# A change to a kernel

A Trainium2 kernel in raw Bass. Each change is traced through the code before it is run; then its result is given, and at the end why.

## The inputs

From the reference program:

~~~python
D_MODEL = 1024
BATCH = 1
SEQ = 1024
DEPTH = 1
DEC_BATCH = 8
DEC_SEQ = 1
PAST_LEN = 8192
PAGE_SIZE = 128
N_MEM = 256
D_MIX = D_MODEL
D_CONV = D_MIX // 2
D_GLA = D_MIX - D_CONV
CONV_W = 31
GLA_HEADS = 4
GLA_DK = D_GLA // 2 // GLA_HEADS
GLA_DV = D_GLA // GLA_HEADS
GLA_RANK = 16
GLA_TAU = 16.0
GLA_CHUNK = 16
XA_HEADS = 4
XA_HD = D_MODEL // XA_HEADS
D_FF = 4 * D_MODEL
EPS = 1e-6
D_IN = 2 * D_CONV + 2 * GLA_HEADS * GLA_DK + GLA_HEADS * GLA_DV + D_GLA + GLA_RANK
kernel_name = 'hybrid_conformer_gla_xattn_decoder_step'
_drawn_inputs = setup_inputs
def setup_inputs(seed: int = 0) -> dict:
    key = jax.random.key(seed)
    ks = jax.random.split(key, 32)
    f32 = jnp.float32
    def nrm(k, shape, scale):
        return scale * jax.random.normal(k, shape, f32)
    return {
        'x_prompt': nrm(ks[0], (BATCH, SEQ, D_MODEL), 1.0),
        'x_sample': nrm(ks[1], (DEC_BATCH, DEC_SEQ, D_MODEL), 1.0),
        'cache_conv': nrm(ks[2], (DEPTH, DEC_BATCH, CONV_W - 1, D_CONV), 0.5),
        'state_gla': nrm(ks[3], (DEPTH, DEC_BATCH, GLA_HEADS, GLA_DK, GLA_DV), 1.0),
        'cache_mem_k': nrm(ks[4], (DEPTH, DEC_BATCH, N_MEM, XA_HEADS, XA_HD), 1.0),
        'cache_mem_v': nrm(ks[5], (DEPTH, DEC_BATCH, N_MEM, XA_HEADS, XA_HD), 1.0),
        'mem_prompt': nrm(ks[6], (BATCH, N_MEM, D_MODEL), 1.0),
        'norm_mix_g': 1.0 + nrm(ks[7], (DEPTH, D_MODEL), 0.02),
        'w_in': nrm(ks[8], (DEPTH, D_MODEL, D_IN), D_MODEL ** -0.5),
        'w_alpha': nrm(ks[9], (DEPTH, GLA_RANK, GLA_HEADS * GLA_DK), GLA_RANK ** -0.5),
        'b_alpha': nrm(ks[10], (DEPTH, GLA_HEADS * GLA_DK), 0.1),
        'w_dw': nrm(ks[11], (DEPTH, CONV_W, D_CONV), CONV_W ** -0.5),
        'b_dw': nrm(ks[12], (DEPTH, D_CONV), 0.02),
        'conv_ln_g': 1.0 + nrm(ks[13], (DEPTH, D_CONV), 0.02),
        'conv_ln_b': nrm(ks[14], (DEPTH, D_CONV), 0.02),
        'gla_norm_g': 1.0 + nrm(ks[15], (DEPTH, GLA_DV), 0.02),
        'w_out': nrm(ks[16], (DEPTH, D_MIX, D_MODEL), D_MIX ** -0.5),
        'norm_xa_g': 1.0 + nrm(ks[17], (DEPTH, D_MODEL), 0.02),
        'mem_norm_g': 1.0 + nrm(ks[18], (DEPTH, D_MODEL), 0.02),
        'w_xq': nrm(ks[19], (DEPTH, D_MODEL, D_MODEL), D_MODEL ** -0.5),
        'w_xk': nrm(ks[20], (DEPTH, D_MODEL, D_MODEL), D_MODEL ** -0.5),
        'w_xv': nrm(ks[21], (DEPTH, D_MODEL, D_MODEL), D_MODEL ** -0.5),
        'w_xo': nrm(ks[22], (DEPTH, D_MODEL, D_MODEL), D_MODEL ** -0.5),
        'norm_ffn_g': 1.0 + nrm(ks[23], (DEPTH, D_MODEL), 0.02),
        'w_up': nrm(ks[24], (DEPTH, D_MODEL, D_FF), D_MODEL ** -0.5),
        'w_down': nrm(ks[25], (DEPTH, D_FF, D_MODEL), D_FF ** -0.5),
        'final_g': 1.0 + nrm(ks[26], (D_MODEL,), 0.02),
    }
def setup_inputs(seed=0):
    import zlib
    import numpy as np
    out = dict(_drawn_inputs(seed))
    spreads = {}
    factors = {'b_dw': 3.599,
     'conv_ln_g': 5.849,
     'conv_ln_b': 7.665,
     'gla_norm_g': 6.857,
     'norm_xa_g': 8.0,
     'mem_norm_g': 2.897,
     'norm_ffn_g': 3.363,
     'final_g': 2.745}
    for name, (base, spread) in spreads.items():
        noise = np.random.default_rng([zlib.crc32(name.encode()), seed]).standard_normal(out[name].shape)
        drawn = base * np.exp(spread * noise) if base else spread * noise
        out[name] = __import__('jax').numpy.asarray(drawn.astype(out[name].dtype))
    for name, factor in factors.items():
        out[name] = (out[name] * factor).astype(out[name].dtype)
    return out
~~~

## The kernel

This version passes the check below. Parts that the changes do not touch are left out, as marked.

~~~python
from contextlib import ExitStack
import concourse.bass as bass
from concourse import mybir
F32 = mybir.dt.float32
F32R = mybir.dt.float32r
I8 = mybir.dt.int8
ALU = mybir.AluOpType
ACT = mybir.ActivationFunctionType
AX = mybir.AxisListType.X
P = 128
D = 1024
KT = D // P
SEQ = 1024
NS = 8
T = NS + SEQ
NB = 3
CB = T // NB
# ... lines 18 to 20 left out
CT = DC // P
CW = 31
H = 4
DK = 64
# ... lines 25 to 82 left out
def build(nc, a, o):
    names = ExitStack()
    with names:
        base = (nc.sbuf_base + 31) // 32 * 32
        def at(name, offset, shape, dt=F32):
# ... lines 88 to 91 left out
        a_op = at("a_op", 0, [P, KT, 2, T], F32R)
# ... lines 93 to 118 left out
        small = at("small", o2, [P, 192])
# ... lines 120 to 136 left out
        q_t = at("q_t", o_q, [P, 2, T])
# ... lines 138 to 160 left out
        q_strip = rstd[:, 0:2 * NS * 38].rearrange("p (a s w) -> p a s w", a=2, s=NS)
        qd_strip = at("qd_strip", CT * 2 * T * 4, [P, 2, NS, 38])
        o_strip = walpha_mask
        o_sample = small[:, 160:192]
        sample_norm = small[:, 80:112]
# ... lines 166 to 247 left out
        q_strip_zeroed = sem("q_strip_zeroed")
        q_strip_ready = sem("q_strip_ready")
        v_spilled = sem("v_spilled")
        v_broadcast = sem("v_broadcast")
        sample_kv = sem("sample_kv")
# ... lines 253 to 310 left out
        def round_cols(t3, r, par_):
            return t3[:, :, NS + 2 * C * r:NS + 2 * C * (r + 1)].rearrange("p (a b) n -> p a b n", b=2)[:, :, par_, :]
# ... lines 313 to 316 left out
        def pt_cols(h, part):
            return a_op[:, 2 * h:2 * h + 2, part, NS + 512:NS + 1024]
# ... lines 319 to 352 left out
        root = small[:, 0:6]
# ... lines 354 to 359 left out
        def _(sp):
# ... lines 361 to 381 left out
            for t in range(4, T_XO + 3):
# ... lines 383 to 397 left out
                if t == T_OUT + 2:
                    sp.wait_ge(v_spilled, 16)
                    wait_full(sp, ("unit", N_UNITS - 1, 1))
                    for pair in range(2):
                        for par_ in range(2):
                            h = 2 * pair + par_
                            sp.dma_start(vb[pair][DK * par_:DK * (par_ + 1), :].rearrange("p (s v) -> p s v", s=NS),
                                         v_spill[:, h * DV:(h + 1) * DV].unsqueeze(0).broadcast_to([DK, NS, DV])
# ... lines 406 to 459 left out
            assert (N_T - first) % 2 == 1
            load_w(N_T - 1, (N_T - 1) % 2)
            for b, (c0, w) in enumerate(END_BLOCKS):
                n = KT // 2 if b == 0 else 2
                for k in range(0, KT, n):
                    sp.wait_ge(y_ready, (KT * b + k + n) // 2)
                    sp.dma_start(o["y"][:, k:k + n, c0:c0 + w], x_res[:, k:k + n, c0:c0 + w]).then_inc(y_stored, 16)
            sp.wait_ge(y_stored, 16 * 10)
        @block.gpsimd
        def _(gp):
            n = 0
            def link(ins):
                nonlocal n
                n += 1
                ins.then_inc(pool_step, 1)
                gp.wait_ge(pool_step, n)
            link(gp.memset(ident[:, :], 0.0))
            link(gp.memset(ones[:, :], 1.0))
            link(gp.affine_select(out=ident[:, :], in_=ident[:, :], compare_op=ALU.not_equal, fill=1.0,
                                  base=0, pattern=[[-1, P]], channel_multiplier=1))
            gp.engine_nop().then_inc(consts_ready, 1)
            def masks():
                link(gp.memset(mask[:, :, :], 1))
                even, odd = even_odd(mask[:, 0, :], 1)
                link(gp.memset(odd, 0))
                link(gp.affine_select(out=even, in_=even, compare_op=ALU.is_equal, fill=0.0,
                                      base=0, pattern=[[-2, C // 2], [0, 1]], channel_multiplier=1))
                for l, s in enumerate(LEVELS):
                    even, odd = even_odd(mask[:, l + 1, :], s)
                    link(gp.memset(even, 0))
                    nb = C // (2 * s)
                    link(gp.affine_select(out=odd, in_=odd, compare_op=ALU.is_ge, fill=0.0,
                                          base=0, pattern=[[-2 * s, nb], [0, s]], channel_multiplier=1))
                    link(gp.affine_select(out=odd, in_=odd, compare_op=ALU.is_ge, fill=0.0,
                                          base=s if s == 1 else s - 1, pattern=[[2 * s, nb], [0, s]], channel_multiplier=-1))
                gp.engine_nop().then_inc(masks_ready, 1)
            def lo(t, slot):
                gp.wait_ge(w_high_done, t + 1)
                for k in (0, KT // 2):
                    part = slice(k, k + KT // 2)
                    src = raw(t)[:, part, :] if isinstance(t, int) else w_raw[:, slot, part, :]
                    gp.tensor_tensor(w_split[:, slot, 1, part, :], src,
                                     w_split[:, slot, 0, part, :].bitcast(F32), ALU.subtract).then_inc(w_low_done, 1)
            lo(0, 0)
            lo(1, 1)
            for p in range(T_OUT):
                lo(p + 2, p % 2)
                if p == PLACE["in", 1]:
                    masks()
                if p == PLACE["in", I_K]:
                    for b in range(2):
                        gp.wait_ge(mem_kv_stored[b], 64)
                    gp.memset(sc_t[:, :, :, :, :], 0.0).then_inc(scores_zeroed, 1)
            gp.wait_ge(ln_scale_ready, 1)
            gp.memset(q_strip[:, :, :, :], 0.0).then_inc(q_strip_zeroed, 1)
            gp.wait_ge(tile_done, T_OUT)
# ... lines 516 to 521 stand in the diff
                v3 = vb[pair][:, :].rearrange("p (s v) -> p s v", s=NS) if pair else vb[0].rearrange("p (s v) -> p s v", s=NS)
                gp.tensor_tensor(v3, v3, kb, ALU.mult).then_inc(sample_kv, 1)
            for m in range(CT):
                gp.wait_ge(operand_high, 16 + m + 1)
                gp.tensor_tensor(a_op[:, m, 1, :], conv_y[:, m, :], a_op[:, m, 0, :].bitcast(F32), ALU.subtract).then_inc(conv_low, 1)
            wait_full(gp, ("smp", 0))
            for pair in range(2):
                db = small[:, 16 + pair * NS:16 + (pair + 1) * NS].unsqueeze(2).broadcast_to([P, NS, DV])
                s3 = st_smp[:, pair, :].rearrange("p (s v) -> p s v", s=NS)
                gp.tensor_tensor(s3, s3, db, ALU.mult).then_inc(sample_kv, 1)
            for pair in range(2):
                gp.wait_ge(sample_kv, 3 + pair)
                gp.tensor_tensor(st_smp[:, pair, :], st_smp[:, pair, :], vb[pair][:, :] if pair else vb[0], ALU.add).then_inc(sample_state, 1)
            assert T_OUT % 2 == 1
            lo(T_OUT + 2, 1)
            with gp.Fori((T_OUT + 3) // 2, N_T // 2) as i:
                lo(i * 2, 0)
                lo(i * 2 + 1, 1)
            lo(N_T - 1, (N_T - 1) % 2)
        @block.scalar
        def _(act):
            n = 0
            def link(ins):
                nonlocal n
                n += 1
                ins.then_inc(scalar_step, 1)
                act.wait_ge(scalar_step, n)
            def w_high(t, slot, count=None):
                if isinstance(t, int) and t >= N_T:
                    return
                if isinstance(t, int):
                    n_loads = t // 4 + 1 if t < T_IN else t // 2 - 3
                    act.wait_ge(w_loaded[t % 4 if t < T_IN else slot], n_loads * 16)
                else:
                    act.wait_ge(w_loaded[slot], (count - 4) * 16 + 16)
                if not isinstance(t, int) or t >= 2:
                    act.wait_ge(tile_done, t - 1)
                src = raw(t) if isinstance(t, int) else w_raw[:, slot, :, :]
                act.activation(w_split[:, slot, 0, :, :], src, ACT.Copy).then_inc(w_high_done, 1)
            def norm(k, n_sums, width=None):
                blocks = [(b * CB, CB) for b in range(NB)] if width is None else [(0, width)]
                for j, (c0, w) in enumerate(blocks):
                    act.wait_ge(sums_ready, n_sums + j + 1)
                    act.activation(rstd[:, c0:c0 + w], M[j % 2][:, 0:w], ACT.Ln, bias=small[:, 128:129],
                                   scale=1.0 / D).then_inc(sums_read, 1)
                act.wait_ge(sums_read, n_sums + len(blocks))
                w = blocks[-1][0] + blocks[-1][1]
                act.activation(rstd[:, 0:w], rstd[:, 0:w], ACT.Exp, scale=-0.5).then_inc(rstd_ready, 1)
            def load_x(i):
                act.dma_start(x_in[:, 2 * i:2 * i + 2, :], a["x"][:, 2 * i:2 * i + 2, :]).then_inc(x_part[i], 16)
            act.wait_ge(params_loaded, 16)
            load_x(0)
            for k in range(KT):
                if k % 4 == 0:
                    act.wait_ge(m_part[k // 4], 16)
                if k == 4:
# ... lines 578 to 588 left out
            act.activation(m_rstd[:, :], M[0][:, 0:MEM], ACT.Ln, bias=small[:, 128:129], scale=1.0 / D).then_inc(sums_read, 1)
# ... lines 590 to 602 left out
            def x_high(k):
                act.wait_ge(x_normed, k + 1)
                act.activation(a_op[:, k, 0, :], x_in[:, k, :], ACT.Copy).then_inc(operand_high, 1)
# ... lines 606 to 623 left out
            def evict(i, b):
                act.wait_ge(tile_done if b == LAST_BLOCK else block_done, T_IN + i + 1 if b == LAST_BLOCK else 2 * i + b + 1)
                bank = PS[0][:, b, 0:CB]
                cols_ = slice(b * CB, (b + 1) * CB)
# ... lines 628 to 652 left out
                elif i < I_V:
                    act.activation(q_t[:, i - I_Q, cols_], bank, ACT.Copy, scale=DK ** -0.5).then_inc(signal, 1)
# ... lines 655 to 689 left out
            def q_copy(u):
# ... lines 691 to 699 left out
                for par_ in range(2):
                    rows = slice(DK * par_, DK * (par_ + 1))
                    dst = qz[pair][rows, :].rearrange("p (c a n s) -> p c a n s", c=NC_, a=2, s=s_)[:, :, par_, :, :]
                    src = even_odd(q_t[rows, pair, NS:T], s_)[0 if l == 0 else 1].rearrange("p (c n) s -> p c n s", c=NC_)
                    act.activation(dst, src, ACT.Copy).then_inc(q_copied, 1)
            def block_select(u):
                l, pair, s = unit(u)
                for g in range(2):
# ... lines 708 to 711 left out
                    for n_ in range(C // (2 * s)):
                        rows = slice(2 * s * n_, 2 * s * n_ + s)
                        ins = act.activation(dst[rows, :, n_, 1, :], src[rows, :, n_, :], ACT.Copy)
                        if n_ == C // (2 * s) - 1:
                            ins.then_inc(misc_free[b], 1)
                        else:
                            link(ins)
# ... lines 719 to 724 left out
            for i in range(N_IN):
                for b in range(NB):
# ... lines 727 to 739 left out
                    if (i, b) == (I_K + 1, 0):
# ... lines 741 to 743 left out
                        link(act.activation(lnz, la[:, :, :], ACT.Abs))
                    if (i, b) == (I_K + 1, 1):
                        link(act.activation(lnz, lnz, ACT.Exp, scale=-1.0))
                    if (i, b) == (I_K + 1, 2):
                        act.activation(lnz, lnz, ACT.Ln, bias=1.0).then_inc(softplus_ready, 1)
                    if (i, b) == (I_Q, 1):
# ... lines 750 to 752 left out
                        act.activation(small[:, 16:32].rearrange("p (a s) -> p a s", a=2), la[:, :, 0:NS],
# ... lines 754 to 769 left out
                    if (i, b) == (I_R + 3, 1):
                        act.activation(small[:, 130:131], small[:, 128:129], ACT.Ln)
                        act.wait_ge(var_ready, 1)
                        link(act.activation(cols(ln_sum), pcols(1), ACT.Ln, bias=small[:, 128:129], scale=1.0 / DC))
# ... lines 774 to 778 left out
            def conv_high(m):
                act.wait_ge(conv_silu, m + 1)
                act.activation(a_op[:, m, 0, :], conv_y[:, m, :], ACT.Copy).then_inc(operand_high, 1)
            def square_round(r):
                for par_ in range(2):
                    act.wait_ge(gla_products, 2 * r + par_ + 1)
                    act.activation(round_cols(sq_t, r, par_), go_bank[r % 2][par_].rearrange("p (a n) -> p a n", a=2),
                                   ACT.Square).then_inc(gla_square, 1)
            def log_round(r):
                for pair in range(2):
                    bank, b, _ = misc(("sum", r, pair))
                    wait_full(act, ("sum", r, pair))
                    act.activation(sc_t[:, pair, 2 * r:2 * r + 2, :, :], bank[:, :].rearrange("p (b c n) -> p c b n", b=2, n=C),
                                   ACT.Ln, bias=small[:, 128:129], scale=1.0 / DV).then_inc(misc_free[b], 1)
# ... lines 793 to 813 left out
            link(act.activation(sample_norm, bank[:, 0:H * NS], ACT.Ln, bias=small[:, 128:129], scale=1.0 / DV))
# ... lines 815 to 817 left out
            for h in range(H):
                rows = sc_t[:, h // 2, :, h % 2, :]
                act.activation(rows, rows, ACT.Exp, scale=-0.5).then_inc(gla_rstd, 1)
            act.wait_ge(sample_gated, 2)
            for h in range(H):
                act.wait_ge(gla_gated, h + 1)
                act.activation(a_op[:, CT + h, 0, :], r_t[:, h, 0:T], ACT.Copy).then_inc(operand_high, 1)
# ... lines 825 to 849 left out
            def q_top(n, b):
# ... lines 851 to 853 left out
                c_ = slice(b * CB, (b + 1) * CB)
                act.activation(a_op[:, n, 0, c_], tmp[:, n % 2, c_], ACT.Copy).then_inc(q_high, 1)
            def exps(n):
# ... lines 857 to 861 left out
                for i in range(2 if kind == "s" else 1):
                    dst = ex[:, 2 * p + i, :] if kind == "s" else ex_smp[:, h, :]
                    act.activation(dst, M[n % 2][:, i * MEM:(i + 1) * MEM], ACT.Exp, bias=small[:, 32 + col + i:33 + col + i],
                                   scale=HD ** -0.5, accum_out=small[:, 40 + col + i:41 + col + i]).then_inc(exp_ready, 1)
# ... lines 866 to 874 left out
            def attn_round(h, u):
                for d in range(2):
                    act.wait_ge(attn_out, 4 * h + (d + 1 if u == 0 else 4))
                    act.activation(a_op[:, 2 * h + d, 0, NS + 512 * u:NS + 512 * (u + 1)], PS[1][:, d, :],
# ... lines 879 to 922 left out
            act.activation(a_op[:, :, 0, 0:NS], M[1][:, 64:128].rearrange("p (k s) -> p k s", s=NS),
# ... lines 924 to 928 left out
            def up(t, j, m, count):
# ... lines 930 to 932 left out
                dst = a_op[:, bass.ds(m, 1), 0, :].rearrange("p a n -> p (a n)")
# ... lines 934 to 964 left out
            for b, (c0, w) in enumerate(END_BLOCKS):
# ... lines 966 to 973 left out
                if b > 0:
                    r0, n_ = END_ROOT[b], len(END_GROUPS[b])
                    act.activation(root[:, r0:r0 + n_], M[b % 2][:, 0:n_], ACT.Sqrt, bias=small[:, 128:129], scale=1.0 / D).then_inc(root_ready, 1)
                    continue
                act.activation(rstd[:, c0:c0 + w], M[0][:, 0:w], ACT.Ln, bias=small[:, 128:129], scale=1.0 / D).then_inc(sums_read, 1)
                act.wait_ge(sums_read, 11)
                act.activation(rstd[:, c0:c0 + w], rstd[:, c0:c0 + w], ACT.Exp, scale=-0.5).then_inc(end_rstd_ready, 1)
                act.activation(root[:, 5:6], small[:, 128:129], ACT.Sqrt)
        @block.tensor
        def _(pe):
            def tile_product(t, slot, src, blocks, k_wait, ks=range(KT), bank=None):
                ps = PS[slot if bank is None else bank]
                for k in ks:
                    if k == 0 and (not isinstance(t, int) or t >= 2):
                        pe.wait_ge(ps_free, t - 1)
                    if k % (KT // 2) == 0:
                        pe.wait_ge(w_low_done, t * 2 + (1 + k // (KT // 2)))
                    k_wait(k)
                    for j, (wp, xp) in enumerate(((0, 0), (0, 1), (1, 0))):
                        for c0, w in blocks:
                            last = pe.matmul(ps[:, c0 // CB, 0:w], w_split[:, slot, wp, k, :], src[:, k, xp, c0:c0 + w],
                                             start=(k == 0 and j == 0), stop=(k == KT - 1 and j == 2))
                if ks[-1] == KT - 1:
                    last.then_inc(tile_done, 1)
            ALL = [(b * CB, CB) for b in range(NB)]
            def wait_lo(n0):
                return lambda k: pe.wait_ge(operand_low, n0 + k + 1)
            def no_wait(k):
                return None
            def sums(need, n_sums, width=None):
                pe.wait_ge(squares_summed, need)
                for j, (c0, w) in enumerate(ALL if width is None else [(0, width)]):
# ... lines 1006 to 1063 left out
            def in_block(i, b, ks=range(KT)):
# ... lines 1065 to 1067 left out
                for k in ks:
                    if b == 0 and k % (KT // 2) == 0:
                        pe.wait_ge(w_low_done, p * 2 + 1 + k // (KT // 2))
                    for j, (wp, xp) in enumerate(((0, 0), (0, 1), (1, 0))):
                        last = pe.matmul(PS[0][:, b, 0:CB], w_split[:, p % 2, wp, k, :], a_op[:, k, xp, b * CB:(b + 1) * CB],
# ... lines 1073 to 1075 left out
            def first_in_tile():
                pe.wait_ge(ps_free, T_IN - 1)
                for k in range(KT):
# ... lines 1079 to 1081 left out
                    for j, (wp, xp) in enumerate(((0, 0), (0, 1), (1, 0))):
                        for b in range(NB):
                            last = pe.matmul(PS[0][:, b, 0:CB], w_split[:, 0, wp, k, :], a_op[:, k, xp, b * CB:(b + 1) * CB],
# ... lines 1085 to 1111 left out
            for n_kv in range(T_IN):
                tile_product(n_kv, n_kv % 2, m_op, [(0, MEM)], wait_lo(0) if n_kv == 0 else no_wait)
# ... lines 1114 to 1137 left out
                    last = pe.matmul(PS[0][:, c % 2, pair * 256:(pair + 1) * 256], k_in[:, c, pair, :],
                                     v_tok[:, c, pair * 256:(pair + 1) * 256], start=True, stop=True)
                last.then_inc(chunk_kv, 1)
            def outputs(r):
                if r == 1:
                    pe.wait_ge(ps_free, T_OUT)
                if r >= 2:
                    pe.wait_ge(gla_square, 2 * (r - 1))
                parts = [(j, 2 * r + j % 2, j // 2, par_) for j in range(4) for par_ in range(2)]
                for j, c, pair, par_ in parts:
                    h = 2 * pair + par_
                    last = pe.matmul(go_bank[r % 2][par_][:, j * C:(j + 1) * C], v_tok[:, c, h * DV:(h + 1) * DV],
                                     sc_t[:, pair, c, par_, :], start=(j == 0), stop=False)
                pe.wait_ge(state_ready, 4 * (2 * r + 1))
                for j, c, pair, par_ in parts:
                    if c >= 1:
                        p0 = DK * par_
                        last = pe.matmul(go_bank[r % 2][par_][:, j * C:(j + 1) * C], state[p0:p0 + DK, c - 1, pair, :],
                                         q_t[p0:p0 + DK, pair, NS + C * c:NS + C * (c + 1)], start=False, stop=(j == 3))
                last.then_inc(gla_out, 1)
            def sums_of(r):
                for pair in range(2):
                    pe.wait_ge(gla_square, 2 * (r + 1))
                    fill(("sum", r, pair), lambda bank: pe.matmul(bank[:, :].rearrange("p (b n) -> p b n", b=2), ones[:, :],
                                                                  sq_t[:, 2 * pair:2 * pair + 2, NS + 2 * C * r:NS + 2 * C * (r + 1)],
                                                                  start=True, stop=True))
            def sample_out(bank):
                for strip, values in ((qd_strip, lambda pair: st_smp[:, pair, :]), (q_strip, lambda pair: vb[pair])):
                    first = strip is qd_strip
                    for pair in range(2):
                        for g in range(2):
                            for j in range(4):
                                s, w0 = 4 * g + j, 6 - 2 * (2 * pair + g)
                                last = pe.matmul(bank[32 * j:32 * j + 32, 0:DV], strip[:, pair, s, w0:w0 + 32],
                                                 values(pair)[:, s * DV:(s + 1) * DV], start=(first and pair == 0 and g == 0),
                                                 stop=(not first and pair == 1 and g == 1))
                return last
            pe.wait_ge(block_read, 2 * N_IN)
            chunk_sum(0)
            chunk_sum(1)
            key_turn(2)
            key_turn(3)
            for g in range(2):
                wait_read(pe, ("unit", N_UNITS - 1, g))
            pe.wait_ge(q_updated, 16)
            pe.wait_ge(conv_normed, CT)
            outputs(0)
            chunk_sum(2)
            chunk_sum(3)
            outputs(1)
            sums_of(0)
            chunk_sum(4)
            chunk_sum(5)
            outputs(2)
            sums_of(1)
            chunk_sum(6)
            chunk_sum(7)
            pe.wait_ge(gla_state_loaded, 16)
            pe.wait_ge(sample_kv, 2)
            pe.wait_ge(q_strip_ready, 1)
            fill(("smp", 0), sample_out)
            sums_of(2)
            outputs(3)
            wait_read(pe, ("smp", 0))
            fill(("smp_turn", 0), lambda bank: pe.transpose(bank[:, 0:P], o_strip[:, :], ident[:, :]))
            def wait_conv(k):
                pe.wait_ge(conv_low, k + 1)
            def wait_gla(k):
                pe.wait_ge(gla_low, k - CT + 1)
# ... lines 1207 to 1215 stand in the diff
                          (T_OUT, range(CT + 1, KT)), (T_OUT + 1, range(CT + 1, KT))):
                tile_product(t, t % 2, a_op, ALL, wait_gla, ks)
            for m in range(2, KT):
                t = T_OUT + m
                tile_product(t, t % 2, a_op, ALL, no_wait)
            sel = ident[:, :].rearrange("p (j r) -> p r j", r=32)[:, 0:2, :]
            def scores(n):
                kind, h, p = UNITS[n]
                bank = M[n % 2]
                if n == 0:
                    pe.wait_ge(sums_read, 7)
                if n >= 2:
                    pe.wait_ge(exp_ready, EXPS[n - 1])
                if kind == "s":
                    if p == 0:
                        pe.wait_ge(k_low_done, h + 1)
                    pe.wait_ge(q_low, NB * (2 * h + 1) + (1, 2, 3, 3)[p])
                    for i in range(2):
                        c0 = NS + C * (2 * p + i)
                        for k in range(2):
                            for j, (qp, kp) in enumerate(((0, 0), (0, 1), (1, 0))):
                                last = pe.matmul(bank[:, i * MEM:(i + 1) * MEM], a_op[:, 2 * h + k, qp, c0:c0 + C],
                                                 k_op[:, h % 2, kp, k, :], start=(k == 0 and j == 0), stop=(k == 1 and j == 2))
                else:
                    pe.wait_ge(sample_q_ready, 2 * h + 2)
                    if h < 2:
                        pe.wait_ge(cache_a_loaded[h], 16)
                    else:
                        pe.wait_ge(cache_b_loaded[h - 2], 16)
                    keys = key_slot(h)
                    for g in range(2):
                        for k in range(2):
                            for j in range(4):
                                s = 4 * g + j
                                last = pe.matmul(bank[32 * j:32 * j + 32, 0:MEM], qzs[:, h % 2, k, s, 1 - g:33 - g],
                                                 keys[:, s, k * MEM:(k + 1) * MEM], start=(g == 0 and k == 0), stop=(g == 1 and k == 1))
                last.then_inc(scores_ready, 1)
            def score_pair(h, *pairs):
                for p in pairs:
                    scores(UNIT_AT["s", h, p])
            def turn(h, u):
                pe.wait_ge(probs_ready, NC_ * h + 4 * (u + 1))
                if h == 0 and u == 0:
                    pe.wait_ge(ps_free, T_XQ + 1)
                elif u == 0:
                    pe.wait_ge(attn_low, 4 * h)
                else:
                    pe.wait_ge(attn_low, 4 * h + 2)
                for mt in range(2):
                    for j in range(4):
                        last = pe.transpose(PS[1][:, mt, j * C:(j + 1) * C], ex[:, 4 * u + j, mt * P:(mt + 1) * P], ident[:, :])
                last.then_inc(probs_turned, 1)
            def values(h, u):
                pe.wait_ge(pt_low, 2 * h + u + 1)
                pe.wait_ge(v_low_done, h + 1)
                for d in range(2):
# ... lines 1272 to 1330 left out
            def xo_block(m, b, ks):
# ... lines 1332 to 1339 left out
                for k in ks:
# ... lines 1341 to 1344 left out
                    for j, (wp, xp) in enumerate(((0, 0), (0, 1), (1, 0))):
                        last = pe.matmul(PS[m][:, b, 0:CB], w_split[:, t % 2, wp, k, :], a_op[:, k, xp, b * CB:(b + 1) * CB],
# ... lines 1347 to 1401 left out
            for m in range(2, KT):
                t = T_XO + m
                tile_product(t, t % 2, a_op, ALL, no_wait, bank=bank_of(t))
# ... lines 1405 to 1411 left out
            def ffn_group(g, first=False, rest=0):
                with pe.Fori(1 if first else 0, KT // 2) as i:
                    for j in range(2):
                        tile_product(g * 16 + i * 2 + (T_FF + j), (T_FF + j) % 2, b_op, ALL, no_wait, bank=bank_of(T_FF + j))
                with pe.Fori(0, KT // 2 - rest) as i:
                    for j in range(2):
                        tile_product(g * 16 + i * 2 + (T_FF + KT + j), (T_FF + j) % 2, a_op, ALL,
                                     last_two(hidden_low, g * 8), bank=bank_of(T_FF + j))
            tile_product(T_FF, T_FF % 2, b_op, ALL, wait_lo(24), bank=bank_of(T_FF))
            sums(25, 7)
            tile_product(T_FF + 1, (T_FF + 1) % 2, b_op, ALL, no_wait, bank=bank_of(T_FF + 1))
# ... lines 1423 to 1427 left out
            def end_block(u, b, ks):
# ... lines 1429 to 1431 left out
                for k in ks:
                    if b == 0 and k % (KT // 2) == 0:
                        pe.wait_ge(w_low_done, u * 2 + (1 + k // (KT // 2)))
                    for j, (wp, xp) in enumerate(((0, 0), (0, 1), (1, 0))):
                        last = pe.matmul(PS[bank_of(u)][:, b, 0:w], w_split[:, u % 2, wp, k, :], a_op[:, k, xp, c0:c0 + w],
# ... lines 1437 to 1475 left out
        def _(dve):
            n = 0
            def link(ins):
                nonlocal n
                n += 1
                ins.then_inc(vector_step, 1)
                dve.wait_ge(vector_step, n)
            dve.memset(small[:, 128:129], EPS).then_inc(eps_ready, 1)
            def low(dst, src, gain, hi, sem_, need):
# ... lines 1485 to 1487 left out
                return dve.scalar_tensor_tensor(out=dst, in0=src, scalar=gain, in1=hi.bitcast(F32),
                                                op0=ALU.mult, op1=ALU.subtract)
# ... lines 1490 to 1494 left out
            def kv_evac(n):
# ... lines 1496 to 1508 left out
                dve.tensor_tensor(dst, PS[p % 2][:, 0, 0:MEM], m_rstd[:, :], ALU.mult).then_inc(ps_free, 1)
            def add_square(k):
                dve.wait_ge(square_done, 1 + k + 1)
                if k == 0:
                    dve.engine_nop().then_inc(squares_summed, 1)
# ... lines 1514 to 1516 left out
            def x_scale(k):
                dve.scalar_tensor_tensor(out=x_in[:, k, :], in0=x_in[:, k, :], scalar=par[:, G_MIX + k:G_MIX + k + 1],
                                         in1=rstd[:, :], op0=ALU.mult, op1=ALU.mult).then_inc(x_normed, 1)
            def x_low(k):
                low(a_op[:, k, 1, :], x_in[:, k, :], None, a_op[:, k, 0, :], operand_high, 8 + k + 1).then_inc(operand_low, 1)
# ... lines 1522 to 1538 left out
            def taps(count):
                nonlocal n_taps
                for m, w in TAPS[n_taps:n_taps + count]:
                    src = halves(conv_in[:, m, w:w + SEQ])
                    t_ = par[:, P_WDW + m * CW + w:P_WDW + m * CW + w + 1]
                    if w == 0:
                        link(dve.tensor_scalar(conv_acc, src, t_, par[:, P_BDW + m:P_BDW + m + 1], ALU.mult, ALU.add))
                    elif w < CW - 1:
                        link(dve.scalar_tensor_tensor(out=conv_acc, in0=src, scalar=t_, in1=conv_acc, op0=ALU.mult, op1=ALU.add))
                    else:
                        link(dve.scalar_tensor_tensor(out=halves(conv_y[:, m, NS:T]), in0=src, scalar=t_, in1=conv_acc,
                                                      op0=ALU.mult, op1=ALU.add))
                        dve.engine_nop().then_inc(taps_done, 1)
                n_taps += count
            def u_product(m):
# ... lines 1554 to 1556 left out
                dve.tensor_tensor(u_, u_, tmp[:, m % 2, NS:T], ALU.mult).then_inc(u_ready, 1)
                dve.tensor_tensor(conv_smp[:, m, :, CW - 1], conv_smp[:, m, :, CW - 1], tmp[:, m % 2, 0:NS],
                                  ALU.mult).then_inc(u_ready, 1)
# ... lines 1560 to 1562 left out
                link(dve.tensor_tensor(pr, conv_smp[:, m, :, :], wd, ALU.mult))
                link(dve.tensor_reduce(conv_y[:, m, 0:NS], pr, AX, ALU.add))
                link(dve.tensor_scalar(conv_y[:, m, 0:NS], conv_y[:, m, 0:NS], par[:, P_BDW + m:P_BDW + m + 1], None, ALU.add))
                dve.engine_nop().then_inc(sample_taps_done, 1)
            def decay_tree():
                dve.wait_ge(a_ready, 1)
                for s in LEVELS:
# ... lines 1570 to 1577 left out
                    else:
                        dst = small[:, 0:16].rearrange("p (a c) -> p a c", a=2)
                    link(dve.tensor_tensor(dst, v[:, :, :, 0], v[:, :, :, 1], ALU.mult))
# ... lines 1581 to 1583 left out
            def q_update(u):
# ... lines 1585 to 1588 left out
                qe, qo = even_odd(q_t[:, pair, NS:T], s)
                if l == 1:
                    dve.tensor_tensor(qe, qe, decay(1, pair, 0), ALU.mult).then_inc(q_updated, 1)
                    dve.tensor_tensor(qo, qo, block_decay(2, pair).unsqueeze(2), ALU.mult).then_inc(q_updated, 1)
                else:
                    dve.tensor_tensor(qo, qo, decay(s, pair, 0), ALU.mult).then_inc(q_updated, 1)
            def k_update(u):
# ... lines 1596 to 1600 left out
                dve.tensor_tensor(ke, ke, decay(max(s, 1), pair, 1), ALU.mult).then_inc(k_updated, 1)
# ... lines 1602 to 1623 left out
            link(dve.memset(conv_in[:, :, 0:CW - 1], 0.0))
# ... lines 1625 to 1637 left out
            wait_in_tile(dve, I_V - 1)
            link(dve.tensor_copy(small[:, 64:80].rearrange("p (a s) -> p a s", a=2), k_t[:, :, 0:NS]))
            dve.engine_nop().then_inc(sample_kq_ready, 1)
            dve.wait_ge(scores_zeroed, 1)
            dve.wait_ge(masks_ready, 1)
            for u in range(N_UNITS):
                unit_step(u)
                taps((1, 5, 1, 5, 1, 5, 1, 6, 1, 7, 3)[u] if u <= 10 else 0)
                if u == 10:
                    assert n_taps == len(TAPS)
                    link(dve.tensor_tensor(ln_sum, conv_y[:, 0, :], conv_y[:, 1, :], ALU.add))
                    link(dve.tensor_tensor(ln_sum, ln_sum, conv_y[:, 2, :], ALU.add))
                    dve.tensor_tensor(ln_sum, ln_sum, conv_y[:, 3, :], ALU.add).then_inc(channel_sum_ready, 1)
                if u == 11:
                    dve.wait_ge(mean_ready, 1)
                    for m in range(CT):
                        dve.scalar_tensor_tensor(out=cols(conv_y[:, m, :]), in0=pcols(1), scalar=-1.0 / DC, in1=cols(conv_y[:, m, :]),
                                                 op0=ALU.mult, op1=ALU.add).then_inc(centered, 1)
                for m in {12: (0, 1, 2), 13: (3,)}.get(u, ()):
                    dve.wait_ge(centered_square, m + 1)
                    if m == 0:
                        dve.engine_nop().then_inc(centered_summed, 1)
                    else:
                        dve.wait_ge(centered_summed, m)
                        dve.tensor_tensor(ln_sum, ln_sum, ln_sq[m - 1], ALU.add).then_inc(centered_summed, 1)
            dve.wait_ge(ln_scale_ready, 1)
            for m in range(CT):
                dve.tensor_tensor(cols(conv_y[:, m, :]), cols(conv_y[:, m, :]), pcols(1), ALU.mult).then_inc(conv_normed, 1)
            def state_after(c):
                dve.wait_ge(chunk_kv, c + 1)
                for h in range(H):
                    p0, pair = DK * (h % 2), h // 2
                    kvp = PS[0][p0:p0 + DK, c % 2, h * DV:(h + 1) * DV]
                    if c == 0:
                        if h == 0:
                            dve.wait_ge(decays_ready, 1)
                            dve.wait_ge(q_updated, 16)
                        dve.tensor_copy(state[p0:p0 + DK, 0, pair, :], kvp).then_inc(state_ready, 1)
                    else:
                        if h == 0:
                            dve.wait_ge(state_ready, H * c)
                        dve.scalar_tensor_tensor(out=state[p0:p0 + DK, c, pair, :], in0=state[p0:p0 + DK, c - 1, pair, :],
                                                 scalar=small[p0:p0 + DK, pair * NC_ + c:pair * NC_ + c + 1], in1=kvp,
                                                 op0=ALU.mult, op1=ALU.add).then_inc(state_ready, 1)
            def gate_round(r):
                if r == 0:
                    for h in range(H):
                        wait_in_tile(dve, I_R + h)
                dve.wait_ge(gla_out, r + 1)
                for par_ in range(2):
                    r4 = round_cols(r_t[:, :, 0:T], r, par_)
                    dve.scalar_tensor_tensor(out=r4, in0=go_bank[r % 2][par_].rearrange("p (a n) -> p a n", a=2),
                                             scalar=par[:, P_GLAG:P_GLAG + 1], in1=r4, op0=ALU.mult, op1=ALU.mult).then_inc(gla_products, 1)
            state_after(0)
            state_after(1)
            gate_round(0)
# ... lines 1694 to 1706 stand in the diff
            state_after(6)
            state_after(7)
            bank, b, _ = misc(("smp", 0))
            wait_full(dve, ("smp", 0))
            dve.tensor_copy(o_strip[:, :], bank[:, 0:DV]).then_inc(misc_free[b], 1)
            gate_round(3)
            bank, b, _ = misc(("smp_turn", 0))
            wait_full(dve, ("smp_turn", 0))
            for pair in range(2):
                src = bank[:, 0:P].rearrange("p (j x a g b) -> p a g j x b", j=4, a=2, g=2, b=2, x=4)[:, pair, :, :, 0, :]
                dst = o_sample[:, 16 * pair:16 * pair + 16].rearrange("p (b g j) -> p g j b", b=2, g=2)
                link(dve.tensor_copy(dst, src))
            dve.engine_nop().then_inc(misc_free[b], 1)
            dve.engine_nop().then_inc(sample_out_read, 1)
            r4 = r_t[:, :, 0:NS]
            dve.scalar_tensor_tensor(out=r4, in0=by_head(o_sample), scalar=par[:, P_GLAG:P_GLAG + 1], in1=r4,
                                     op0=ALU.mult, op1=ALU.mult).then_inc(sample_gated, 1)
            dve.wait_ge(sample_gated, 1)
            dve.wait_ge(sample_rstd, 1)
            dve.tensor_tensor(r4, r4, by_head(sample_norm), ALU.mult).then_inc(sample_gated, 1)
            def gate(h):
                dve.wait_ge(gla_rstd, h + 1)
                dve.wait_ge(gla_products, 2 * NR)
                r3 = r_t[:, h, NS:T].rearrange("p (c n) -> p c n", n=C)
                dve.tensor_tensor(r3, r3, sc_t[:, h // 2, :, h % 2, :], ALU.mult).then_inc(gla_gated, 1)
            def gla_rest(h):
                low(a_op[:, CT + h, 1, :], r_t[:, h, 0:T], None, a_op[:, CT + h, 0, :], operand_high, 21 + h).then_inc(gla_low, 1)
            gate(0)
            gate(1)
            gla_rest(0)
            gate(2)
            gla_rest(1)
            gate(3)
            gla_rest(2)
            gla_rest(3)
            def residual_tile(t, m, gain, n_op, n_sq):
                dve.wait_ge(tile_done, t + 1)
                dve.tensor_tensor(cols(x_res[:, m, :]), cols(x_res[:, m, :]), pcols(bank_of(t)), ALU.add).then_inc(ps_free, 1)
                if gain is not None:
                    low(b_op[:, m, 1, :], x_res[:, m, :], par[:, gain + m:gain + m + 1], b_op[:, m, 0, :],
                        operand_high, n_op + m + 1).then_inc(operand_low, 1)
                dve.wait_ge(square_done, n_sq + m + 1)
                if m == 0:
                    dve.engine_nop().then_inc(squares_summed, 1)
                else:
                    dve.wait_ge(squares_summed, n_sq + m)
                    dve.tensor_tensor(acc[:, :], acc[:, :], tmp[:, m % 2, :], ALU.add).then_inc(squares_summed, 1)
            for m in range(KT):
                if m in (0, 2):
                    dve.wait_ge(x_res_loaded[m // 2], 16)
                residual_tile(T_OUT + m, m, G_XA, 24, 9)
            def key_low(h):
                dve.wait_ge(k_high_done, h + 1)
                dve.tensor_tensor(k_op[:, h % 2, 1, :, :], k_raw[:, :, :], k_op[:, h % 2, 0, :, :].bitcast(F32),
                                  ALU.subtract).then_inc(k_low_done, 1)
            def value_low(h):
# ... lines 1763 to 1765 left out
            def row_max(n):
# ... lines 1767 to 1769 left out
                link(dve.tensor_reduce(small[:, 32 + col:32 + col + w], M[n % 2][:, 0:w * MEM].rearrange("p (a n) -> p a n", a=w),
                                       AX, ALU.max))
                dve.tensor_scalar(small[:, 32 + col:32 + col + w], small[:, 32 + col:32 + col + w], -(HD ** -0.5), None,
                                  ALU.mult).then_inc(max_ready, 1)
            def row_scale(n):
# ... lines 1775 to 1777 left out
                link(dve.reciprocal(small[:, 40 + col:40 + col + w], small[:, 40 + col:40 + col + w]))
                for i in range(w):
                    part = ex[:, 2 * p + i, :] if kind == "s" else ex_smp[:, h, :]
                    dve.tensor_scalar(part, part, small[:, 40 + col + i:41 + col + i], None,
                                      ALU.mult).then_inc(probs_ready if kind == "s" else sample_probs, 1)
# ... lines 1783 to 1791 left out
            def attn_rest(h, u):
                for d in range(2):
                    dve.wait_ge(attn_high, 4 * h + 2 * u + d + 1)
                    c0 = NS + 512 * u
                    dve.tensor_tensor(a_op[:, 2 * h + d, 1, c0:c0 + 512], PS[1][:, d, :],
                                      a_op[:, 2 * h + d, 0, c0:c0 + 512].bitcast(F32), ALU.subtract).then_inc(attn_low, 1)
# ... lines 1798 to 1806 left out
            def q_evict(n, b):
# ... lines 1808 to 1813 left out
                c_ = slice(b * CB, (b + 1) * CB)
                signal = ps_free if b == LAST_BLOCK else q_evicted
                dve.tensor_tensor(tmp[:, j, c_], PS[bank_of(t)][:, b, 0:CB], rstd[:, c_], ALU.mult).then_inc(signal, 1)
            def q_rest(n, b):
                h, j = n // 2, n % 2
                c_ = slice(b * CB, (b + 1) * CB)
                low(a_op[:, n, 1, c_], tmp[:, j, c_], None, a_op[:, n, 0, c_], q_high, NB * n + b + 1).then_inc(q_low, 1)
# ... lines 1821 to 1830 left out
            link(dve.memset(qzs[:, :, :, :, :], 0.0))
# ... lines 1832 to 1867 left out
            link(dve.memset(pz[:, :, :, :, :], 0.0))
# ... lines 1869 to 1891 left out
            dve.tensor_tensor(a_op[:, :, 1, 0:NS], M[1][:, 64:128].rearrange("p (k s) -> p k s", s=NS),
                              a_op[:, :, 0, 0:NS].bitcast(F32), ALU.subtract).then_inc(sample_attn_low, 1)
# ... lines 1894 to 1897 left out
            def up(t, j, m, count):
                dve.wait_ge(tile_done, t + 1)
                dve.scalar_tensor_tensor(out=cols(tmp[:, j, :]), in0=pcols(bank_of(T_FF + j)), scalar=0.0,
                                         in1=cols(rstd[:, :]), op0=ALU.max, op1=ALU.mult).then_inc(ps_free, 1)
                dve.wait_ge(hidden_high, count + 1)
                hi = a_op[:, bass.ds(m, 1), 0, :].rearrange("p a n -> p (a n)").bitcast(F32)
                dst = a_op[:, bass.ds(m, 1), 1, :].rearrange("p a n -> p (a n)")
# ... lines 1905 to 1939 left out
            def end_scale(b, quarters):
# ... lines 1941 to 1948 left out
                for q in quarters:
                    x_ = x_res[:, 2 * q:2 * q + 2, c0:c0 + w]
                    dve.tensor_tensor(x_, x_, r.unsqueeze(1).broadcast_to([P, 2, w]), ALU.mult).then_inc(y_ready, 1)
# ... lines 1952 to 1970 left out
def kernel(x_prompt, x_sample, cache_conv, state_gla, cache_mem_k, cache_mem_v, mem_prompt, norm_mix_g, w_in,
# ... lines 1972 to 2002 left out
    arrays = {
# ... lines 2004 to 2009 left out
        "state": np.asarray(state_gla)[0].reshape(NS, 2, 2, DK, DV).transpose(2, 3, 1, 0, 4).reshape(P, 2, NS, DV),
# ... lines 2011 to 2017 left out
    ins = {k: nc.dram_tensor(f"in_{k}", v.shape, F32, kind="ExternalInput").ap() for k, v in arrays.items()}
# ... lines 2019 to 2023 left out
    return (y[NS:].reshape(1, SEQ, D), y[:NS].reshape(NS, 1, D),
            r["conv_p"].transpose(2, 1, 0).reshape(1, 1, CW - 1, DC),
            r["conv_s"].transpose(2, 3, 1, 0).reshape(1, NS, CW - 1, DC),
            r["gla_p"].reshape(2, DK, 2, DV).transpose(2, 0, 1, 3).reshape(1, 1, H, DK, DV),
            r["gla_s"].reshape(2, DK, 2, NS, DV).transpose(3, 2, 0, 1, 4).reshape(1, NS, H, DK, DV),
            r["mk"].transpose(2, 1, 0).reshape(1, 1, MEM, H, HD),
            r["mv"].transpose(1, 0, 2).reshape(1, 1, MEM, H, HD))
~~~

## The check

Each version is built for the chip and then run in the instruction-level simulator with its race detector on. The run must end, and the outputs must be finite and agree with the reference within bounds. A version can fail by a data race, a semaphore race, a deadlock, NaN or inf, wrong values, a read of memory that it has not written, or a refusal by the build. The simulator fills memory that was never written with NaN and refuses most reads of bytes that still belong to an earlier tile.

## Change 1, to the kernel above

~~~diff
--- before.py
+++ after.py
@@ -516,6 +516,13 @@
             gp.memset(qd_strip[:, :, :, :], 0.0).then_inc(q_strip_zeroed, 1)
             gp.wait_ge(decays_ready, 1)
             gp.wait_ge(sample_kq_ready, 1)
+            gp.wait_ge(q_strip_zeroed, 2)
+            for par_ in range(2):
+                rows = slice(DK * par_, DK * (par_ + 1))
+                link(gp.tensor_copy(q_strip[rows, :, :, 6 + par_], q_t[rows, :, 0:NS]))
+                link(gp.tensor_tensor(qd_strip[rows, :, :, 6 + par_], q_t[rows, :, 0:NS],
+                                      small[rows, 16:32].rearrange("p (a s) -> p a s", a=2), ALU.mult))
+            gp.engine_nop().then_inc(q_strip_ready, 1)
             gp.wait_ge(v_broadcast, 64)
             for pair in range(2):
                 kb = small[:, 64 + pair * NS:64 + (pair + 1) * NS].unsqueeze(2).broadcast_to([P, NS, DV])
@@ -1207,9 +1214,9 @@
             t = T_OUT
             tile_product(t, t % 2, a_op, ALL[:2], wait_conv, range(0, 2))
             sums_of(3)
+            tile_product(t, t % 2, a_op, ALL[2:], no_wait, range(0, 2))
             pe.wait_ge(sample_squared, 1)
             fill(("smp_sum", 0), lambda bank: pe.matmul(bank[:, 0:H * NS], ones[:, :], sample_norm, start=True, stop=True))
-            tile_product(t, t % 2, a_op, ALL[2:], no_wait, range(0, 2))
             tile_product(t, t % 2, a_op, ALL, wait_conv, range(2, CT))
             tile_product(t + 1, (t + 1) % 2, a_op, ALL, wait_conv, range(0, CT))
             for t, ks in ((T_OUT, range(CT, CT + 1)), (T_OUT + 1, range(CT, CT + 1)),
@@ -1694,13 +1701,6 @@
             state_after(2)
             state_after(3)
             gate_round(1)
-            dve.wait_ge(q_strip_zeroed, 2)
-            for par_ in range(2):
-                rows = slice(DK * par_, DK * (par_ + 1))
-                link(dve.tensor_copy(q_strip[rows, :, :, 6 + par_], q_t[rows, :, 0:NS]))
-                link(dve.tensor_tensor(qd_strip[rows, :, :, 6 + par_], q_t[rows, :, 0:NS],
-                                       small[rows, 16:32].rearrange("p (a s) -> p a s", a=2), ALU.mult))
-            dve.engine_nop().then_inc(q_strip_ready, 1)
             state_after(4)
             state_after(5)
             gate_round(2)
~~~

### Trace

1. The hunks, in order.
- Hunk 1 (GpSimd): adds `gp.wait_ge(q_strip_zeroed, 2)`, two linked copies into `q_strip[rows, :, :, 6 + par_]`, two linked products into `qd_strip`, reading `q_t[rows, :, 0:NS]` and `small[rows, 16:32]`, then the `q_strip_ready` increment.
- Hunk 2 (TensorE): moves `tile_product(t, t % 2, a_op, ALL[2:], no_wait, range(0, 2))` ahead of `pe.wait_ge(sample_squared, 1)` and the `("smp_sum", 0)` fill.
- Hunk 3 (VectorE): removes the same strip block, with its waits on `q_strip_zeroed` and `vector_step`.

2. Are the operands legal on GpSimd? `q_strip` is a view of `rstd`; `qd_strip`, `q_t` and `small` come from `at`, all SBUF and F32. Shapes: `par_` 0 gives partitions 0..63, `par_` 1 gives 64..127; output, `q_t` slice and the `small` view are each [64, 2, 8]. Inputs and output start on the same partition. No PSUM operand appears, which the Trainium skill, "GPSIMD Engine Reference", forbids; `tensor_copy` and `tensor_tensor` are Pool operations by the same page.

3. Do the zeroing writes finish before the strip writes? Both memsets carry `.then_inc(q_strip_zeroed, 1)`; the wait for 2 needs both. Each new instruction goes through `link`, so the four are serial. The Pool `n` simply grows by four; no printed wait on another engine uses `pool_step`. On VectorE `n` shrinks by four, and the `link` counts adjust with it.

4. Is `q_t[:, :, 0:NS]` written before the Pool reads it? The writer is `evict`: `act.activation(q_t[:, i - I_Q, cols_], ...)` for `i < I_V`. VectorE runs `wait_in_tile(dve, I_V - 1)`, a linked copy, then increments `sample_kq_ready`. The Pool waits `gp.wait_ge(sample_kq_ready, 1)` just above the new block. The body of `wait_in_tile` is left out; the name of the semaphore and the index `I_V - 1` cover the q tiles. Further, `gp.wait_ge(tile_done, T_OUT)` and `ln_scale_ready` stand earlier. `q_update` writes only `q_t[:, pair, NS:T]`, disjoint from columns 0..7.

5. Is `small[:, 16:32]` ready? ScalarE writes it at `(I_Q, 1)`; the increment on that activation is left out. The Pool waits `decays_ready` at 1 directly above, the wait that also precedes its own read `db = small[:, 16 + pair * NS:...]`. VectorE used that same wait in `state_after(0)`. `decay_tree` writes `small[:, 0:16]`, other bytes.

6. Do the earlier strip writes hit live data? `qd_strip` at offset `CT * 2 * T * 4` overlays `a_op[:, CT, 0, :]`; `q_strip` overlays `rstd`. The Pool memsets already wrote the whole of both, after `ln_scale_ready` and `tile_done >= T_OUT`. The new writes follow those memsets and cover a subset, so earlier users are ordered by those waits. Later users: `sample_out` waits `pe.wait_ge(q_strip_ready, 1)`, incremented by the `engine_nop` after the last `link` wait, the same form as `consts_ready`. One increment, one threshold.

7. What did the removed VectorE block order? `q_strip_ready` formerly told TensorE that `gate_round(1)` had issued. TensorE still has `outputs(3)` waiting on `gla_square >= 4`, which `square_round(1)` raises after `gla_products`, so `go_bank[1]` reuse is closed there. VectorE also lost its view of the memsets; its later write near the overlay, `gla_rest(0)` into `a_op[:, CT, 1, :]`, waits on `operand_high` 21, downstream of `sample_gated` and the `smp` fill. `qd_strip` spans 608 floats, below T = 1032, so it stays inside part 0. The removed links also separated `gate_round(1)` from `state_after(4)`; the latter waits `chunk_kv >= 5` and `state_ready >= 16` itself and touches `state` and `PS[0]`, not `r_t`.

8. Is there a wait cycle? The new Pool block depends only on its own memsets and the earlier waits; it precedes `v_broadcast`, so `q_strip_ready` comes no later in the dependency graph than before.

9. Hunk 2: the third block of `PS[t % 2]`, k = 0, 1. It waits on `ps_free >= t - 1` and `w_low_done >= 2t + 1`, both already met by the `ALL[:2]` call, whose `wait_conv` covers `a_op` k 0, 1. Is bank 2 of `PS[1]` (T_OUT odd) still read by another engine? If `go_bank` or a misc bank lay there, `sample_squared` could have been the guard. `sums_of(3)` still comes first and waits `gla_square >= 8`, covering every `square_round` read, which follow the `gla_products` of `gate_round`. The split of `ALL[:2]` before `sums_of(3)` and `ALL[2:]` after fits that guard. The `go_bank` and `misc` definitions are left out. `start` falls on k = 0, j = 0 in a bank of its own; no `tile_done` increment moves, since `ks[-1]` is 1.

10. No printed line shows a fault. The riskiest new access is the Pool read of `q_t[rows, :, 0:NS]`, closed by `gp.wait_ge(sample_kq_ready, 1)`; next is the earlier matmul into bank 2, closed by the `gla_square` wait in `sums_of(3)`. The version should pass.

Verdict before the run: it passes the check (chance of passing: 77 in 100).

### Result

The version passed the check. It also gave the right result on a Trainium2 chip.

## Why change 1 passed

A near version failed with a data race:

~~~text
RaceCondition: Serialization hazard (Pool instruction with Q7 core 0 reading SBUF partitions 64-79 then Pool instruction with Q7 core 4 reading SBUF partitions 64-79): the earlier instruction is Pool instruction #119 and engine Pool is only synchronized with Pool instructions through #115 when the current instruction issues; two Q7 cores both reading, or both writing, the same 16 SBUF partitions at the same time can corrupt data and hang the Pool engine (seen on trn2 hardware). Make the Pool engine wait for the earlier instruction's completion before it issues the current one.
Earlier instruction:
[cut]
~~~

From that version to this one:

~~~diff
--- before.py
+++ after.py
@@ -520,7 +520,8 @@
             for par_ in range(2):
                 rows = slice(DK * par_, DK * (par_ + 1))
-                gp.tensor_copy(q_strip[rows, :, :, 6 + par_], q_t[rows, :, 0:NS]).then_inc(q_strip_ready, 1)
-                gp.tensor_tensor(qd_strip[rows, :, :, 6 + par_], q_t[rows, :, 0:NS],
-                                 small[rows, 16:32].rearrange("p (a s) -> p a s", a=2), ALU.mult).then_inc(q_strip_ready, 1)
+                link(gp.tensor_copy(q_strip[rows, :, :, 6 + par_], q_t[rows, :, 0:NS]))
+                link(gp.tensor_tensor(qd_strip[rows, :, :, 6 + par_], q_t[rows, :, 0:NS],
+                                      small[rows, 16:32].rearrange("p (a s) -> p a s", a=2), ALU.mult))
+            gp.engine_nop().then_inc(q_strip_ready, 1)
             gp.wait_ge(v_broadcast, 64)
             for pair in range(2):
@@ -1201,5 +1202,5 @@
             pe.wait_ge(gla_state_loaded, 16)
             pe.wait_ge(sample_kv, 2)
-            pe.wait_ge(q_strip_ready, 4)
+            pe.wait_ge(q_strip_ready, 1)
             fill(("smp", 0), sample_out)
             sums_of(2)
~~~

The tightest place is the Pool block, whose `par_` 1 instructions cover partitions 64..127 only. The line that holds it is the last `link(gp.tensor_tensor(qd_strip[rows, ...` call: its `gp.wait_ge(pool_step, n)` makes Pool wait for completion before the 128-partition `gp.tensor_tensor(v3, v3, kb, ALU.mult)`.

The near version had no `link` on the four instructions. Pool was synchronized through #115, likely the `qd_strip` memset (`q_strip_zeroed` at 2). Four instructions later comes #119, likely the `par_` 1 product, reading partitions 64-79 on core 0. The current instruction, on core 4, is likely the `v3` product. In the earlier kernel the strip block ran on VectorE, so no such Pool instruction preceded that product.

The rule comes from the message: two Q7 cores both reading, or both writing, the same 16 partitions need a completion wait between them. The Trainium skill, "GPSIMD Engine Reference", says consecutive Pool instructions are no barrier.

The near version on a chip, and a version linking only the last instruction: not run.

The trace in hindsight. Step 3 decided it with "Each new instruction goes through `link`", but only as serial order among the four. It did not check the next Pool instruction, the `v3` product, or the Q7 core hazard. Step 10 therefore ranked the `q_t` read as riskiest, while the near version broke at the links.

Steps 2, 4, 5, 7 and 9 rested on left-out lines: `at` and `rstd`, `wait_in_tile`, the increment behind `decays_ready`, the wait inside `low`, `go_bank` and `misc`. The race-detector pass settles the ordering doubts among those for this run: no unordered access was reported on `q_t[:, :, 0:NS]`, `small[:, 16:32]` or bank 2 of `PS[1]`.

To carry over. When a block moves onto GpSimd with operands starting at partition 64, check that a completion wait on Pool separates it from the next Pool instruction over all 128 partitions, even where both only read those partitions.
